# A change to a kernel

A Trainium2 kernel in raw Bass. Each change is traced through the code before it is run; then its result is given, and at the end why.

## The inputs

From the reference program:

~~~python
D_MODEL = 1024
BATCH = 1
SEQ = 256
DEPTH = 1
EPS = 1e-6
ROPE_THETA = 10000.0
Q_BLOCK = 128
A_HEADS = 8
A_HEAD_DIM = 64
A_WIDTH = A_HEADS * A_HEAD_DIM
MOBA_BLOCK = 256
MOBA_TOPK = 3
B_HEADS = 8
B_NOPE = 64
B_ROPE = 32
B_QK = B_NOPE + B_ROPE
B_V = 64
B_Q_RANK = 384
B_KV_RANK = 256
B_WIDTH = B_HEADS * B_V
D_FF = 4 * D_MODEL
IN_SPLITS = (A_WIDTH, A_WIDTH, A_WIDTH, B_Q_RANK, B_KV_RANK, B_ROPE, D_MODEL, D_MODEL)
IN_WIDTH = sum(IN_SPLITS)
kernel_name = "hybrid_gated_moba_mla_block"
_drawn_inputs = setup_inputs
def setup_inputs(seed: int = 0) -> dict:
    key = jax.random.key(seed)
    ks = jax.random.split(key, 15)
    def dense(k, fan_in, shape):
        return jax.random.normal(k, shape, jnp.float32) * fan_in ** -0.5
    def gain(k, shape):
        return 1.0 + 0.02 * jax.random.normal(k, shape, jnp.float32)
    return {
        "x": jax.random.normal(ks[0], (BATCH, SEQ, D_MODEL), jnp.float32),
        "g_mix": gain(ks[1], (DEPTH, D_MODEL)),
        "w_in": dense(ks[2], D_MODEL, (DEPTH, D_MODEL, IN_WIDTH)),
        "b_gate": 0.02 * jax.random.normal(ks[3], (DEPTH, 2, D_MODEL), jnp.float32),
        "g_cq": gain(ks[4], (DEPTH, B_Q_RANK)),
        "w_q_up": dense(ks[5], B_Q_RANK, (DEPTH, B_Q_RANK, B_HEADS * B_QK)),
        "g_ckv": gain(ks[6], (DEPTH, B_KV_RANK)),
        "w_kv_up": dense(ks[7], B_KV_RANK, (DEPTH, B_KV_RANK, B_HEADS * (B_NOPE + B_V))),
        "w_o_a": dense(ks[8], A_WIDTH, (DEPTH, A_WIDTH, D_MODEL)),
        "w_o_b": dense(ks[9], B_WIDTH, (DEPTH, B_WIDTH, D_MODEL)),
        "w_out": dense(ks[10], D_MODEL, (DEPTH, D_MODEL, D_MODEL)),
        "g_mlp": gain(ks[11], (DEPTH, D_MODEL)),
        "w_ff1": dense(ks[12], D_MODEL, (DEPTH, D_MODEL, D_FF)),
        "w_ff2": dense(ks[13], D_FF, (DEPTH, D_FF, D_MODEL)),
        "g_final": gain(ks[14], (D_MODEL,)),
    }
def setup_inputs(seed=0):
    import zlib
    import numpy as np
    out = dict(_drawn_inputs(seed))
    spreads = {}
    factors = {'g_mix': 8.0, 'b_gate': 8.0, 'g_cq': 8.0, 'g_ckv': 8.0, 'g_mlp': 9.054, 'g_final': 8.278}
    for name, (base, spread) in spreads.items():
        noise = np.random.default_rng([zlib.crc32(name.encode()), seed]).standard_normal(out[name].shape)
        drawn = base * np.exp(spread * noise) if base else spread * noise
        out[name] = jnp.asarray(drawn.astype(out[name].dtype))
    for name, factor in factors.items():
        out[name] = (out[name] * factor).astype(out[name].dtype)
    return out
~~~

## The kernel

This version passes the check below. Parts that the changes do not touch are left out, as marked.

~~~python
from contextlib import ExitStack
import numpy as np
import concourse.bass as bass
from concourse import mybir
F32 = mybir.dt.float32
F32R = mybir.dt.float32r
BF16 = mybir.dt.bfloat16
ALU = mybir.AluOpType
ACT = mybir.ActivationFunctionType
AX_X = mybir.AxisListType.X
P = 128
SEQ, D = 256, 1024
TT = SEQ // P
KT = D // P
A_HEADS, A_DIM = 8, 64
# ... lines 16 to 21 stand in the diff
ROPE_THETA = 10000.0
SCALE_A = float(A_DIM) ** -0.5
SCALE_B = float(B_QK) ** -0.5
MASKED = -3.0e38
ROOT_D = float(D) ** 0.5
QUART = 256
HALF = 512
COL_QA, COL_KA, COL_VA = 0, A_WIDTH, 2 * A_WIDTH
COL_CQ = 3 * A_WIDTH
COL_CKV = COL_CQ + Q_RANK
CKV_W = KV_RANK + B_ROPE
COL_GATE = COL_CKV + CKV_W
CQ, CKV, KA, QA, VA, QB0, QB1, KVB0, KVB1, GATE0 = range(10)
NGATE = 2 * D // HALF
CHUNKS = GATE0 + NGATE
SHAPE = {CQ: (Q_RANK, KT), CKV: (CKV_W, KT), KA: (HALF, KT), QA: (HALF, KT), VA: (HALF, KT),
         QB0: (4 * B_QK, 3), QB1: (4 * B_QK, 3), KVB0: (HALF, 2), KVB1: (HALF, 2)}
SHAPE.update({GATE0 + n: (HALF, KT) for n in range(NGATE)})
SLOTS = 4
SLOT_W = 2048
UNITS_OF = {}
_u = 0
for _c in range(CHUNKS):
    _n = 2 if SHAPE[_c][1] == KT else 1
# ... lines 46 to 48 left out
U_WO = _u
# ... lines 50 to 54 left out
GROUPS = [(path, t, range(h, h + (4 >> t))) for path in range(2) for t in range(TT)
# ... lines 56 to 61 left out
S_BANK = 4
S_HALF = HALF // 2
O_GROUP = [max(g for g in range(NG) if GROUPS[g][:2] == (path, t)) for path in range(2) for t in range(TT)]
T_BANK = (6, 4)
O_BANK = 7
QK_BANK = (7, 4, 5, 6)
# ... lines 68 to 82 left out
def rope_tables(dim):
    half = dim // 2
# ... lines 85 to 87 left out
    c = np.concatenate([cos, cos], axis=1).reshape(TT, P, dim).transpose(1, 0, 2)
    s = np.concatenate([-sin, sin], axis=1).reshape(TT, P, dim).transpose(1, 0, 2)
    return np.ascontiguousarray(np.stack([c, s], axis=1))
def hybrid_block(nc, x, g_mix, w_in, b_gate, g_cq, w_q_up, g_ckv, w_kv_up, w_o_a, w_o_b, w_out,
# ... lines 92 to 100 left out
    with ExitStack() as ctx:
        def sb(name, shape, dt):
            return ctx.enter_context(nc.sbuf_tensor(name, shape, dt))
        def sem(name):
            return ctx.enter_context(nc.semaphore(name))
# ... lines 106 to 113 left out
        qkT_b = sb("qkT_b", [P, 2, 8, SEQ], F32)
        rows = sb("rows", [P, 4, HALF], F32)
        prob = sb("prob", [P, 4, HALF], F32)
        k_rope = sb("k_rope", [P, TT, B_ROPE], F32)
        k_tmp = sb("k_tmp", [P, 2, B_ROPE], F32)
        tab_a = sb("tab_a", [P, 2, TT, A_DIM], F32)
        tab_b = sb("tab_b", [P, 2, TT, B_ROPE], F32)
# ... lines 121 to 134 left out
        with ExitStack() as mixer:
# ... lines 136 to 138 left out
            qkT_a = mixer.enter_context(nc.sbuf_tensor("qkT_a", [P, 2, 4, SEQ], F32))
# ... lines 140 to 143 left out
        ps = ctx.enter_context(nc.psum_tensor("ps", [P, 8, HALF], F32))
# ... lines 145 to 149 left out
        g_mlp_row = qkT_b[:, 1, 0:4, :].rearrange("p a b -> p (a b)")
        g_fin_row = qkT_b[:, 1, 4:8, :].rearrange("p a b -> p (a b)")
        oT_hi = lat_hi[:, :, :].rearrange("p (path k) s -> p path k s", path=2)
        oT_lo = lat_lo[:, :, :].rearrange("p (path k) s -> p path k s", path=2)
# ... lines 154 to 157 left out
        left_raw = [rows[:, 2 * p:2 * p + 2, :].rearrange("p a b -> p (a b)") for p in range(2)]
        p1_copy, v_sum, q_sum = t3_raw[:, 0, :], t3_raw[:, 1, :], t24_raw[:, 0, :]
        final_rows = qkT_b[:, 0, :, :].rearrange("p (t a) b -> p t (a b)", t=TT)
# ... lines 161 to 168 left out
        grow_landed = sem("grow_landed")
        first_landed = [sem(f"first_landed{u}") for u in range(2)]
        raw_landed = [sem(f"raw_landed{s}") for s in range(SLOTS)]
        out_stored = sem("out_stored")
        zeroed = sem("zeroed")
        const_ready = sem("const_ready")
        whi_ready = sem("whi_ready")
        wlo_ready = sem("wlo_ready")
        chunk_half = sem("chunk_half")
        w2_used = sem("w2_used")
        x_turned = sem("x_turned")
        xT_hi_done = sem("xT_hi_done")
        xT_lo_done = sem("xT_lo_done")
        chunk_done = sem("chunk_done")
        act_read = sem("act_read")
        ssq_done = sem("ssq_done")
        var_done = sem("var_done")
        rstd_done = sem("rstd_done")
        lat_rows = sem("lat_rows")
        latT = sem("latT")
        latT_hi = sem("latT_hi")
        latT_lo = sem("latT_lo")
        rope_part = sem("rope_part")
        rows_dve = sem("rows_dve")
        rows_act = sem("rows_act")
        krope_done = sem("krope_done")
        qk_turned = sem("qk_turned")
        qkT_ready = sem("qkT_ready")
        scored = sem("scored")
        max_ready = sem("max_ready")
        p_ready = sem("p_ready")
        p_turned = sem("p_turned")
        pT_ready = sem("pT_ready")
        pv_done = sem("pv_done")
        rrow_ready = sem("rrow_ready")
        p_scaled = sem("p_scaled")
        oT_hi_done = sem("oT_hi_done")
        oT_lo_done = sem("oT_lo_done")
        gate_lin = sem("gate_lin")
        gate_done = sem("gate_done")
        y_done = sem("y_done")
        m_part = sem("m_part")
        m_rows = sem("m_rows")
        m_turned = sem("m_turned")
        mT_hi = sem("mT_hi")
        mT_lo = sem("mT_lo")
        mix_done = sem("mix_done")
        res_done = sem("res_done")
        h_rows = sem("h_rows")
        h_turned = sem("h_turned")
        hT_hi = sem("hT_hi")
        hT_lo = sem("hT_lo")
# ... lines 221 to 247 left out
        fin_scaled = sem("fin_scaled")
        fin_gain = sem("fin_gain")
        fin_sum = sem("fin_sum")
        fin_ssq = sem("fin_ssq")
        fin_eps = sem("fin_eps")
        fin_rstd = sem("fin_rstd")
        gfin_ready = sem("gfin_ready")
        fin_rows = sem("fin_rows")
        fin_rows_act = sem("fin_rows_act")
        out_stored_act = sem("out_stored_act")
        ACT_READ = {CQ: (lat_rows, 2), CKV: (lat_rows, 4), VA: (act_read, 2), QB0: (rows_act, 2),
                    QB1: (rows_act, 4), KVB0: (rows_act, 6), KVB1: (rows_act, 8)}
        DVE_READ = {CKV: (krope_done, 2), KA: (rows_dve, 2), QA: (rows_dve, 4), QB0: (rows_dve, 6),
                    QB1: (rows_dve, 8)}
        DVE_READ.update({GATE0 + q: (gate_lin, TT * (q + 1)) for q in range(NGATE)})
        def used(u):
            for c in range(CHUNKS):
                first, n, _ = UNITS_OF[c]
                if first <= u < first + n:
                    if u < first + n - 1:
                        return chunk_half, 1 + sum(UNITS_OF[b][1] == 2 for b in range(c))
                    return chunk_done, TT * (c + 1)
            if u < U_OUT:
                return y_done, 4 + u - U_WO + 1
# ... lines 272 to 277 stand in the diff
            for c in range(CHUNKS):
                first, n, kts = UNITS_OF[c]
                if first <= u < first + n:
                    k0, w = (u - first) * kts, SHAPE[c][0]
                    if c in (QB0, QB1):
                        return w_q_v[:, :, (c - QB0) * w:(c - QB0 + 1) * w]
                    if c in (KVB0, KVB1):
                        return w_kv_v[:, :, (c - KVB0) * w:(c - KVB0 + 1) * w]
                    col = {CQ: COL_CQ, CKV: COL_CKV, KA: COL_KA, QA: COL_QA, VA: COL_VA}.get(
                        c, COL_GATE + (c - GATE0) * HALF)
                    return w_in_v[:, k0:k0 + kts, col:col + w]
            if u < U_OUT:
                n, path = divmod(u - U_WO, 2)
                return w_o_v[path][:, :, n * HALF:(n + 1) * HALF]
            n, k = divmod(u - U_OUT, 2)
            return w_out_v[:, 4 * k:4 * k + 4, n * HALF:(n + 1) * HALF]
        def unit_width(u):
            if u >= U_FF:
                return SLOT_W
            s = unit_source(u).shape
            return s[1] * s[2]
        block = ctx.enter_context(nc.Block())
        @block.sync
        def _(sp):
            def load_unit(u):
                s, src = u % SLOTS, unit_source(u)
                dst = raw[:, s, 0:unit_width(u)].rearrange("p (k n) -> p k n", k=src.shape[1])
                if u >= SLOTS:
                    sp.wait_ge(wlo_ready, 2 * (u - SLOTS) + 2)
                sp.dma_start(dst, src).then_inc(raw_landed[s], 16)
            def load_first(u, h):
                src = unit_source(u)
                dst = raw[:, u, 0:unit_width(u)].rearrange("p (k n) -> p k n", k=src.shape[1])
                k = slice(2 * h, 2 * h + 2)
                sp.dma_start(dst[:, k, :], src[:, k, :]).then_inc((first_landed[u], raw_landed[u])[h], 16)
# ... lines 313 to 371 left out
        def _(pool):
# ... lines 373 to 389 left out
            def inverse_root(src, dst, w, width, rest=EPS):
                pool.tensor_scalar(var[:, dst:dst + w], src, 1.0 / width, rest, ALU.mult,
# ... lines 392 to 394 left out
                pool.tensor_tensor(rstd[:, dst:dst + w], var[:, dst:dst + w], neg_half[:, 0:w],
# ... lines 396 to 398 left out
            def scaled(src, dst, factor):
                pool.tensor_scalar(rstd[:, dst:dst + TT], rstd[:, src:src + TT], factor, None,
# ... lines 401 to 451 left out
        def _(act):
            def copy(dst, src, scale=1.0):
                return nc.scalar.activation(dst, src, ACT.Copy, scale=scale)
            def high(u, h):
                s, w = u % SLOTS, unit_width(u) // 2
                if u < 2:
                    act.wait_ge((first_landed[u], raw_landed[u])[h], 16)
                elif h == 0:
                    act.wait_ge(raw_landed[s], 16 * (u // SLOTS + 1))
                    if u >= SLOTS:
                        act.wait_ge(*used(u - SLOTS))
                copy(whi[:, s, h * w:(h + 1) * w], raw[:, s, h * w:(h + 1) * w]).then_inc(whi_ready, 1)
            def high_unit(u):
                high(u, 0)
                high(u, 1)
            def squares(src, n, col, junk):
                nc.scalar.activation(junk, src, ACT.Square, accum_out=ssq[:, col:col + 1]).then_inc(ssq_done, 1)
            def chunk(c, t):
                act.wait_ge(chunk_done, TT * c + t + 1)
                return ps[:, 2 * (c % 2) + t, 0:SHAPE[c][0]]
            def qkT_copy(e):
                act.wait_ge(qk_turned, e + 1)
                bank = QK_BANK[e % 4]
                src = ps[:, bank, :].rearrange("p (b s) -> p b s", b=4)
                if e < 4:
                    which, t = 1 - e // 2, e % 2
# ... lines 478 to 489 stand in the diff
                    r = rstd[:, N_CKV + t:N_CKV + t + 1]
                    h = 4 * (c - KVB0)
                    copy(v_b[:, t, h * B_V:(h + 4) * B_V].rearrange("p (h n) -> p h n", h=4),
                         src[:, :, B_NOPE:B_NOPE + B_V], r)
                else:
# ... lines 495 to 501 stand in the diff
            act.dma_start(grow[:, :], g_mix[0].rearrange("(k p) -> k p", p=P)).then_inc(gmix_landed, 16)
            act.wait_ge(zeroed, 4)
            nc.scalar.activation(rrow[:, 0, 0:TT], neg_half[:, :], ACT.Exp)
            high(0, 0)
            act.wait_ge(gains_turned, 1)
            copy(gcol[:, 0:KT], ps[:, G_BANK, 0:KT]).then_inc(gcol_ready, 1)
            act.wait_ge(gcol_ready, 1)
            def x_high(k0, k1):
                for k in range(k0, k1):
                    if k % 2 == 0:
                        act.wait_ge(x_turned, k // 2 + 1)
                    copy(xT_hi[:, k, :], ps[:, 4 + k // 2, (k % 2) * SEQ:(k % 2 + 1) * SEQ],
                         gcol[:, k:k + 1]).then_inc(xT_hi_done, 1)
            x_high(0, 4)
            high(0, 1)
            high(1, 0)
            x_high(4, 8)
            high(1, 1)
            for i in range(len(X_PARTS)):
                act.wait_ge(x_landed[i], 16)
            for t in range(TT):
                squares(xs[:, t, :], D, N_MIX + t, rows[:, 2 * t:2 * t + 2, :].rearrange("p a b -> p (a b)"))
                high_unit(2 + t)
            high_unit(4)
            act.wait_ge(rstd_done, RSTD_MIX)
            for t in range(TT):
                copy(cq_rows[:, t, :], chunk(CQ, t), rstd[:, N_MIX + t:N_MIX + t + 1]).then_inc(lat_rows, 1)
            act.wait_ge(lat_rows, 2)
            for t in range(TT):
                squares(cq_rows[:, t, :], Q_RANK, N_CQ + t, prob[:, 2 + t, 0:Q_RANK])
            high_unit(5)
            high_unit(6)
            for t in range(TT):
                copy(ckv_rows[:, t, :], chunk(CKV, t)[:, 0:KV_RANK],
                     rstd[:, N_MIX + t:N_MIX + t + 1]).then_inc(lat_rows, 1)
            act.wait_ge(lat_rows, 4)
            for t in range(TT):
                squares(ckv_rows[:, t, :], KV_RANK, N_CKV + t, prob[:, 2 + t, 0:KV_RANK])
            high_unit(7)
            act.wait_ge(gains_turned, 2)
            copy(gcol[:, KT:KT + 5], ps[:, GLAT_BANK, 0:5]).then_inc(gcol_ready, 1)
            act.wait_ge(gcol_ready, 2)
            for k in range(5):
                if k % 2 == 0:
                    act.wait_ge(latT, k // 2 + 1)
                copy(lat_hi[:, k, :], ps[:, 4 + k // 2, (k % 2) * SEQ:(k % 2 + 1) * SEQ],
# ... lines 548 to 557 left out
            for t in range(TT):
                copy(v_a[:, t, :], chunk(VA, t), rstd[:, N_MIX + t:N_MIX + t + 1]).then_inc(act_read, 1)
# ... lines 560 to 566 left out
            up_both(KVB0)
# ... lines 568 to 570 left out
            def exps(g):
                path, t, heads = GROUPS[g]
                keys = P * (t + 1)
# ... lines 574 to 576 left out
                for i, h in enumerate(heads):
                    col = g % 2 * S_HALF + i // 2 * keys
                    e = nc.scalar.activation(prob[:, g % 2, i * keys:(i + 1) * keys],
                                             ps[:, S_BANK + i % 2, col:col + keys], ACT.Exp,
                                             bias=negmax[:, g, i:i + 1],
                                             accum_out=rowsum[:, 2 * path + t, h:h + 1])
# ... lines 583 to 589 left out
            def oT_high(j):
                path, t = divmod(j, 2)
                act.wait_ge(pv_done, O_GROUP[j] + 1)
                copy(oT_hi[:, path, :, t * P:(t + 1) * P],
                     ps[:, O_BANK, :].rearrange("p (b s) -> p b s", b=4)).then_inc(oT_hi_done, 1)
            def pT_copy(g):
# ... lines 596 to 598 left out
                copy(prob[:, 2 + g % 2, :], ps[:, T_BANK[g % 2], :]).then_inc(pT_ready, 1)
            up_both(KVB1)
# ... lines 601 to 621 left out
            def turned_high(j, done, ready, t, half, scale=1.0):
                act.wait_ge(done, j + 1)
                copy(xT_hi[:, 4 * half:4 * half + 4, t * P:(t + 1) * P],
# ... lines 625 to 634 left out
            def res_squares(i, done, col):
                act.wait_ge(done, i + 1)
                t, n = divmod(i, 2)
                squares(xs[:, t, n * HALF:(n + 1) * HALF], HALF, col + i, prob[:, i, :])
# ... lines 639 to 651 left out
            def relu(c, p):
                act.wait_ge(u_done, c * 2 + p + 1)
                nc.scalar.activation(prob[:, p, :], ps[:, 4 + p, :], ACT.Relu).then_inc(u_act, 1)
# ... lines 655 to 658 left out
            def high_w1(c, p):
                s, w = ff_landed(c, p), SLOT_W // 2
                act.wait_ge(u_done, c * 2 + p - 1)
                for h in range(2):
                    copy(whi[:, s, h * w:(h + 1) * w], raw[:, s, h * w:(h + 1) * w]).then_inc(w1_hi, 1)
            def high_blocks(c, p):
                s, w = ff_landed(c, 2 + p), SLOT_W // 2
                act.wait_ge(w2_used, c * 2 + p - 1)
                copy(whi[:, s, w:], raw[:, s, w:]).then_inc(w2_hi, 1)
                act.wait_ge(t1_summed[p], c * 16)
                copy(whi[:, s, 0:w], raw[:, s, 0:w]).then_inc(w2_hi, 1)
            def high_t24(c, p):
                act.wait_ge(t24_ready, c * 2 + p - 1)
                copy(t24_hi[p], t24_raw[:, :, :].rearrange("p a b -> p (a b)")).then_inc(w2_hi, 1)
            def high_t3(c, p):
                act.wait_ge(t3_summed[p], c * 16)
                copy(t3_hi[p], t3_raw[:, p, :]).then_inc(w2_hi, 1)
            def high_last(p):
                s, w = ff_landed(FAST, 2 + p), SLOT_W // 2
                act.wait_ge(w2_used, FAST * 2 + p - 1)
                for h in range(2):
                    copy(whi[:, s, h * w:(h + 1) * w], raw[:, s, h * w:(h + 1) * w]).then_inc(last_hi, 1)
            def relu_square(c, p):
                act.wait_ge(u_done, c * 2 + p + 1)
                nc.scalar.activation(prob[:, p, :], ps[:, U_BANK, :], ACT.Relu).then_inc(u_act, 1)
                act.wait_ge(u_act, c * 2 + p + 1)
                nc.scalar.activation(rows[:, 2 * p + 1, :], prob[:, p, :], ACT.Square).then_inc(u_sq, 1)
            def lefts_high(c, p):
                act.wait_ge(w2_used, c * 2 + p - 1)
                act.wait_ge(s_part, c * 6 + 3 * p - 3)
                copy(left_hi_of[p][:, 0:LEFTS], left_raw[p][:, 0:LEFTS]).then_inc(left_hi, 1)
            def u_high(p):
                act.wait_ge(u_sq, FAST * 2 + p + 1)
                act.wait_ge(w2_used, FAST * 2 + p - 1)
                copy(left_hi_of[p][:, HALF:], left_raw[p][:, HALF:]).then_inc(uT_hi_done, 1)
# ... lines 694 to 717 left out
            copy(lat_hi[:, 0:4, 0:P], ps[:, 6, :].rearrange("p (b s) -> p b s", b=4)).then_inc(uT_hi_done, 1)
# ... lines 719 to 723 left out
            copy(lat_hi[:, 0:4, P:2 * P], ps[:, 7, :].rearrange("p (b s) -> p b s", b=4)).then_inc(uT_hi_done, 1)
# ... lines 725 to 735 left out
            copy(p1_copy, ps[:, P1, :]).then_inc(p1_read, 1)
# ... lines 737 to 739 left out
            def final_act(t, n):
# ... lines 741 to 746 left out
                copy(final_rows[:, t, cols], final_rows[:, t, cols],
                     rstd[:, N_FIN + t:N_FIN + t + 1]).then_inc(fin_rows_act, 1)
            res_squares(0, fin_res, SSQ_FIN)
            res_squares(1, fin_res, SSQ_FIN)
            final_act(0, 0)
            res_squares(2, fin_res, SSQ_FIN)
            act.wait_ge(ssq_done, 13)
            nc.scalar.activation(var[:, 10:11], ssq[:, SSQ_FIN + 2:SSQ_FIN + 3], ACT.Copy,
                                 bias=D * EPS).then_inc(fin_eps, 1)
            act.wait_ge(fin_res, 4)
            squares(xs[:, 1, HALF:HALF + QUART], QUART, SSQ_FIN + 3, prob[:, 3, 0:QUART])
            final_act(0, 1)
            final_act(1, 0)
            act.wait_ge(fin_rows_act, 3)
            act.dma_start(out_v[:, 1, 0:HALF], final_rows[:, 1, 0:HALF]).then_inc(out_stored_act, 16)
        @block.vector
        def _(dve):
            def low(u, h):
                s, w = u % SLOTS, unit_width(u) // 2
                dve.wait_ge(whi_ready, 2 * u + h + 1)
                nc.vector.tensor_tensor(wlo[:, s, h * w:(h + 1) * w], raw[:, s, h * w:(h + 1) * w],
                                        whi[:, s, h * w:(h + 1) * w].bitcast(F32),
                                        ALU.subtract).then_inc(wlo_ready, 1)
            def low_unit(u):
                low(u, 0)
                low(u, 1)
            def chunk(c, t):
# ... lines 774 to 780 stand in the diff
                shape = dict(h=heads)
                a = tmp_a.rearrange("p (h n) -> p h n", **shape)
                b = tmp_b.rearrange("p (h n) -> p h n", **shape)
                cos, sin = bcast(tab[:, 0, t, :], heads), bcast(tab[:, 1, t, :], heads)
                nc.vector.scalar_tensor_tensor(out=a, in0=src, scalar=r, in1=cos, op0=ALU.mult, op1=ALU.mult)
                nc.vector.scalar_tensor_tensor(out=b[:, :, 0:half], in0=src[:, :, half:dim], scalar=r,
                                               in1=sin[:, :, 0:half], op0=ALU.mult, op1=ALU.mult)
                nc.vector.scalar_tensor_tensor(out=b[:, :, half:dim], in0=src[:, :, 0:half], scalar=r,
                                               in1=sin[:, :, half:dim], op0=ALU.mult,
# ... lines 790 to 795 stand in the diff
                    src = chunk(c, t).rearrange("p (h n) -> p h n", h=A_HEADS)
                    col = (N_MIX if c == KA else R_QA) + t
                    slot = 2 * (c - KA) + t
                    rotate(src, rows[:, slot, :].rearrange("p (h n) -> p h n", h=A_HEADS), tab_a, t,
                           rstd[:, col:col + 1], A_HEADS, A_DIM, prob[:, 0, :],
                           prob[:, 1, :], rows_dve, slot)
            def rotate_qb(c):
                for t in range(TT):
# ... lines 804 to 817 stand in the diff
            dve.wait_ge(gcol_ready, 1)
            def x_low(k0, k1):
                for k in range(k0, k1):
                    dve.wait_ge(xT_hi_done, k // 2 * 2 + 2)
                    nc.vector.scalar_tensor_tensor(out=xT_lo[:, k, :],
                                                   in0=ps[:, 4 + k // 2, (k % 2) * SEQ:(k % 2 + 1) * SEQ],
                                                   scalar=gcol[:, k:k + 1], in1=xT_hi[:, k, :].bitcast(F32),
                                                   op0=ALU.mult, op1=ALU.subtract).then_inc(xT_lo_done, 1)
            x_low(0, 4)
            low(0, 1)
            low(1, 0)
            x_low(4, 8)
            low(1, 1)
            for u in range(2, 7):
                low_unit(u)
            dve.wait_ge(tab_landed, 32)
            dve.wait_ge(rstd_done, RSTD_MIX)
            for t in range(TT):
                dve.wait_ge(lat_rows, 3 + t)
                rotate(chunk(CKV, t)[:, KV_RANK:CKV_W].rearrange("p (h n) -> p h n", h=1),
                       k_rope[:, t:t + 1, :], tab_b, t, rstd[:, N_MIX + t:N_MIX + t + 1], 1, B_ROPE,
                       k_tmp[:, 0, :], k_tmp[:, 1, :], krope_done, t)
            low_unit(7)
            dve.wait_ge(gcol_ready, 2)
            for k in range(5):
                dve.wait_ge(latT_hi, min(k // 2 * 2 + 2, 5))
                nc.vector.scalar_tensor_tensor(out=lat_lo[:, k, :],
                                               in0=ps[:, 4 + k // 2, (k % 2) * SEQ:(k % 2 + 1) * SEQ],
                                               scalar=gcol[:, KT + k:KT + k + 1],
                                               in1=lat_hi[:, k, :].bitcast(F32),
                                               op0=ALU.mult, op1=ALU.subtract).then_inc(latT_lo, 1)
            low_unit(8)
            rotate_a(KA)
            low_unit(9)
            low_unit(10)
            dve.wait_ge(rstd_done, RSTD_QA)
            rotate_a(QA)
            low_unit(11)
            low_unit(12)
            low_unit(13)
            dve.wait_ge(rstd_done, RSTD_QB)
            rotate_qb(QB0)
            low_unit(14)
# ... lines 861 to 867 stand in the diff
                n = len(heads)
                top = negmax[:, 2 * pair:2 * pair + 2, 0:n]
                dve.wait_ge(scored, pair + 1)
                nc.vector.tensor_reduce(top.rearrange("p g (j b) -> p b (g j)", b=2) if n == 4 else
                                        top.rearrange("p g b -> p b g"),
                                        ps[:, S_BANK:S_BANK + 2, :].rearrange("p b (j k) -> p b j k", j=n),
                                        AX_X, ALU.max, negate=True).then_inc(max_ready, 1)
            def p_scale(g):
                path, t, heads = GROUPS[g]
                keys, n = P * (t + 1), len(heads)
                r = rrow[:, 2 * path + t, heads[0]:heads[0] + n]
                dve.wait_ge(p_ready, g + 1)
                nc.vector.reciprocal(r, rowsum[:, 2 * path + t, heads[0]:heads[0] + n]).then_inc(rrow_ready, 1)
                dve.wait_ge(rrow_ready, g + 1)
                p = prob[:, g % 2, :].rearrange("p (h k) -> p h k", h=n)
                nc.vector.tensor_tensor(p, p, r.unsqueeze(2).broadcast_to([P, n, keys]),
                                        ALU.mult).then_inc(p_scaled, 1)
            def oT_low(j):
                path, t = divmod(j, 2)
                dve.wait_ge(oT_hi_done, j + 1)
                nc.vector.tensor_tensor(oT_lo[:, path, :, t * P:(t + 1) * P],
                                        ps[:, O_BANK, :].rearrange("p (b s) -> p b s", b=4),
                                        oT_hi[:, path, :, t * P:(t + 1) * P].bitcast(F32),
                                        ALU.subtract).then_inc(oT_lo_done, 1)
            def gate_rows(q):
                for t in range(TT):
                    g = gates[:, t, q * HALF:(q + 1) * HALF]
# ... lines 895 to 901 stand in the diff
                if 2 * pair - 1 in O_GROUP:
                    oT_low(O_GROUP.index(2 * pair - 1))
                p_scale(2 * pair)
                p_scale(2 * pair + 1)
                low_unit(U_GATE + AHEAD + 1 + pair)
                if pair % 2 == 1:
                    if pair == 1:
                        dve.wait_ge(bias_landed, 32)
                    gate_rows(pair // 2)
            oT_low(3)
            low_unit(U_GATE + AHEAD + 1 + PAIRS)
            gate_rows(NGATE - 1)
            def gated(i):
                t, n = divmod(i, 2)
                if i:
                    dve.wait_ge(m_rows, i)
                for path in range(2):
                    q = 2 * path + n
                    dve.wait_ge(gate_done, TT * q + t + 1)
                    dve.wait_ge(y_done, 2 * i + path + 1)
                    m = nc.vector.scalar_tensor_tensor(out=prob[:, path, :],
                                                       in0=gates[:, t, q * HALF:(q + 1) * HALF],
                                                       scalar=1.0, in1=ps[:, Y_BANK[i] + path, :],
                                                       op0=ALU.add, op1=ALU.mult)
                m.then_inc(m_part, 1)
                dve.wait_ge(m_part, i + 1)
                nc.vector.tensor_tensor(rows[:, i, :], prob[:, 0, :], prob[:, 1, :], ALU.add)\
# ... lines 929 to 949 left out
            def residual(i, done, ready):
                t, n = divmod(i, 2)
                dve.wait_ge(done, i + 1)
                xr = xs[:, t, n * HALF:(n + 1) * HALF]
                nc.vector.tensor_tensor(xr, ps[:, ROW_BANK[i], :], xr, ALU.add).then_inc(ready, 1)
            def h_norm(t):
# ... lines 956 to 959 left out
                nc.vector.scalar_tensor_tensor(out=rows[:, 2 * t:2 * t + 2, :].rearrange("p a b -> p (a b)"),
# ... lines 961 to 1023 left out
            def left_sums(c, p):
# ... lines 1025 to 1027 left out
                nc.vector.tensor_tensor(r[:, S3:S1 + 1, :], r[:, A11:A22 + 1:2, :], bcast(r[:, A21, :], 2),
# ... lines 1029 to 1074 left out
            def square(c, p):
                dve.wait_ge(u_act, c * 2 + p + 1)
                nc.vector.scalar_tensor_tensor(out=prob[:, 2 + p, :], in0=ps[:, 4 + p, :], scalar=0.0,
                                               in1=prob[:, p, :], op0=ALU.max, op1=ALU.mult)\
# ... lines 1079 to 1149 left out
            nc.vector.scalar_tensor_tensor(out=prob[:, 0, 0:QUART], in0=tail, scalar=1.0, in1=tail,
# ... lines 1151 to 1161 left out
        def _(pe):
            def product(dst, a_hi, a_lo, b_hi, b_lo, start, stop):
                nc.tensor.matmul(dst, a_hi, b_hi, start=start, stop=False)
                nc.tensor.matmul(dst, a_hi, b_lo, start=False, stop=False)
                return nc.tensor.matmul(dst, a_lo, b_hi, start=False, stop=stop)
            def turn(bank, srcs, width, done):
                for b, src in enumerate(srcs):
                    m = nc.tensor.transpose(ps[0:width, bank, b * P:(b + 1) * P], src, ident[:, :])
                m.then_inc(done, 1)
            def blocks(ap, w=P):
                return [ap[:, b * w:(b + 1) * w] for b in range(4)]
            def proj(c, k):
                first, n, kts = UNITS_OF[c]
                w, kn = SHAPE[c]
                u = first + k // kts
                if k % kts == 0:
                    pe.wait_ge(wlo_ready, 2 * u + (1 if kts % 2 == 0 else 2))
                elif kts % 2 == 0 and k % kts == kts // 2:
                    pe.wait_ge(wlo_ready, 2 * u + 2)
                if k == 0 and c - 2 in ACT_READ:
                    pe.wait_ge(*ACT_READ[c - 2])
                if k == 0 and c - 2 in DVE_READ:
                    pe.wait_ge(*DVE_READ[c - 2])
                up = QB0 <= c <= KVB1
                a_hi, a_lo, k0 = (lat_hi, lat_lo, 0 if c < KVB0 else 3) if up else (xT_hi, xT_lo, 0)
                for t in range(TT):
                    m = product(ps[:, 2 * (c % 2) + t, 0:w],
                                a_hi[:, k0 + k, t * P:(t + 1) * P], a_lo[:, k0 + k, t * P:(t + 1) * P],
                                whi[:, u % SLOTS, k % kts * w:(k % kts + 1) * w],
                                wlo[:, u % SLOTS, k % kts * w:(k % kts + 1) * w],
                                k == 0, k == kn - 1)
                    if k == kn - 1:
                        m.then_inc(chunk_done, 1)
                if k % kts == kts - 1 and k < kn - 1:
                    m.then_inc(chunk_half, 1)
            def proj_all(c, start=0, end=None):
                for k in range(start, SHAPE[c][1] if end is None else end):
# ... lines 1199 to 1209 stand in the diff
                pe.wait_ge(lat_rows, 4)
                tiles = [cq_rows[:, :, k * P:(k + 1) * P] for k in range(3)] + \
                        [ckv_rows[:, :, k * P:(k + 1) * P] for k in range(2)]
                turn(4, [tiles[k][:, t, :] for k in (0, 1) for t in range(TT)], P, latT)
                turn(5, [tiles[k][:, t, :] for k in (2, 3) for t in range(TT)], P, latT)
                turn(6, [tiles[k][:, t, :] for k in (4,) for t in range(TT)], P, latT)
            pe.wait_ge(warm_ready, 1)
            for _ in range(WARM_UP):
                nc.tensor.matmul(ps[:, 0, 0:P], warm[:, :], warm[:, :], start=True, stop=True)
            def turn_x(b):
                turn(4 + b, [xs[:, t, k * P:(k + 1) * P] for k in (2 * b, 2 * b + 1) for t in range(TT)],
                     P, x_turned)
            pe.wait_ge(const_ready, 3)
            pe.wait_ge(gmix_landed, 16)
            nc.tensor.transpose(ps[:, G_BANK, 0:KT], grow[:, :], ident[0:KT, 0:KT]).then_inc(gains_turned, 1)
            for b in range(2):
                pe.wait_ge(x_landed[b], 16)
                turn_x(b)
            for _ in range(REWARM):
                nc.tensor.matmul(ps[:, 0, 0:P], warm[:, :], warm[:, :], start=True, stop=True)
            for k in range(KT):
                if k == 3:
                    pe.wait_ge(x_landed[2], 16)
# ... lines 1233 to 1252 left out
            proj_all(QB0)
            proj_all(QB1)
            turn_qk(4)
            turn_qk(5)
            proj_all(KVB0)
            turn_qk(6)
            turn_qk(7)
            proj_all(KVB1)
            def masks(pair):
                t = GROUPS[2 * pair][1]
                keys = P * (t + 1)
                if pair == 0:
                    pe.wait_ge(qkT_ready, 11)
                else:
                    pe.wait_ge(pT_ready, 2 * pair)
                n = HALF // keys
                for b in range(2):
                    dst = ps[:, S_BANK + b, :].rearrange("p (j k) -> p j k", j=n)[:, :, t * P:keys]
                    nc.tensor.matmul(dst, ident_h[:, :], bcast(causal[:, :], n), start=True, stop=False,
                                     skip_group_check=True)
            def scores(pair):
                path, t, _ = GROUPS[2 * pair]
                keys = P * (t + 1)
# ... lines 1276 to 1290 stand in the diff
                if g == 0:
                    pe.wait_ge(qkT_ready, 12)
                elif g % 2 == 0:
                    pe.wait_ge(pT_ready, g - 1)
                turn(T_BANK[g % 2], blocks(prob[:, g % 2, :]), P, p_turned)
            def values(g):
                path, t, heads = GROUPS[g]
                pe.wait_ge(pT_ready, g + 1)
                if g == 0:
                    pe.wait_ge(act_read, 2)
                if g == NG // 2:
                    pe.wait_ge(rows_act, 8)
                if g - 1 in O_GROUP:
                    pe.wait_ge(oT_lo_done, O_GROUP.index(g - 1) + 1)
                v = (v_a, v_b)[path]
                for i in range(0, len(heads), 2):
                    for kb in range(t + 1):
                        for j in (i, i + 1):
                            h, b = heads[j], j * (t + 1) + kb
                            m = nc.tensor.matmul(ps[h % 2 * 64:h % 2 * 64 + 64, O_BANK, h // 2 * P:(h // 2 + 1) * P],
                                                 v[:, kb, h * 64:(h + 1) * 64],
                                                 prob[:, 2 + g % 2, b * P:(b + 1) * P],
                                                 start=(kb == 0), stop=(kb == t))
                m.then_inc(pv_done, 1)
            for slot in range(NGATE * KT):
                if slot in (1, 2):
                    turn_qk(6 + 2 * slot)
                    turn_qk(7 + 2 * slot)
                if slot in SCORE_SLOT:
                    masks(SCORE_SLOT.index(slot))
                if slot in VALUE_SLOT:
                    g = 2 * VALUE_SLOT.index(slot)
                    values(g)
                    values(g + 1)
                if slot in SCORE_SLOT:
                    scores(SCORE_SLOT.index(slot))
                if slot in TURN_SLOT:
                    g = 2 * TURN_SLOT.index(slot)
                    turn_p(g)
                    turn_p(g + 1)
                proj(GATE0 + slot // KT, slot % KT)
            def mixer_out(i):
                t, n = divmod(i, 2)
                for path in range(2):
                    u = U_WO + 2 * n + path
                    if t == 0:
                        pe.wait_ge(wlo_ready, 2 * u + 2)
                    if path == 0:
# ... lines 1339 to 1345 left out
                    for k in range(4):
                        m = product(ps[:, Y_BANK[i] + path, :], oT_hi[:, path, k, t * P:(t + 1) * P],
                                    oT_lo[:, path, k, t * P:(t + 1) * P],
# ... lines 1349 to 1351 left out
            def turn_m(i):
# ... lines 1353 to 1355 left out
                turn(4 + i, blocks(rows[:, i, :]), P, m_turned)
# ... lines 1357 to 1383 left out
            def turn_h(t):
                pe.wait_ge(h_rows, t + 1)
                for half in range(2):
                    turn(4 + 2 * t + half, blocks(rows[:, 2 * t + half, :]), P, h_turned)
            turn_h(0)
            out_proj(3, 0, KT)
            def mlp_in(p):
                s = (U_FF + p) % SLOTS
                four = ps[:, U_BANK, :].rearrange("p (b s) -> p b s", b=4)
                for f, dst in enumerate((four[:, 0:4:3, :], four[:, 1:3, :])):
                    for k in range(KT):
                        w = slice(k * 256 + f * P, k * 256 + (f + 1) * P)
                        h_hi, h_lo = (h[:, k, :].rearrange("p (t s) -> p t s", t=TT) for h in (xT_hi, xT_lo))
                        m = product(dst, whi[:, s, w], wlo[:, s, w], h_hi, h_lo, k == 0, k == KT - 1)
# ... lines 1398 to 1455 left out
            def turn_u(t):
                pe.wait_ge(u_sq, t + 1)
                turn(6 + t, blocks(prob[:, 2 + t, :]), P, u_turned)
# ... lines 1459 to 1513 left out
def kernel(**inputs):
# ... lines 1515 to 1519 left out
    given += [("rope_a", rope_tables(A_DIM)), ("rope_b", rope_tables(B_ROPE))]
# ... lines 1521 to 1524 left out
    for i, (shape, dtype) in enumerate(_OUTS):
# ... lines 1526 to 1530 left out
~~~

## The check

Each version is built for the chip and then run in the instruction-level simulator with its race detector on. The run must end, and the outputs must be finite and agree with the reference within bounds. A version can fail by a data race, a semaphore race, a deadlock, NaN or inf, wrong values, a read of memory that it has not written, or a refusal by the build. The simulator fills memory that was never written with NaN and refuses most reads of bytes that still belong to an earlier tile.

## Change 1, to the kernel above

~~~diff
--- before.py
+++ after.py
@@ -16,6 +16,7 @@
 A_WIDTH = A_HEADS * A_DIM
 B_HEADS, B_NOPE, B_ROPE, B_V = 8, 64, 32, 64
 B_QK = B_NOPE + B_ROPE
+NOPE_4, ROPE_4 = 4 * B_NOPE, 4 * B_ROPE
 Q_RANK, KV_RANK = 384, 256
 D_FF = 4 * D
 EPS = 1e-6
@@ -272,6 +273,8 @@
             if u < U_FF:
                 return mix_done, 3 + (u - U_OUT) // 2
             return (u_done, 2) if u < U_FF + 2 else (w2_used, u - U_FF - 1)
+        def turned_blocks(e):
+            return 2 if e >= 10 else 3
         def bcast(ap, n):
             return ap.unsqueeze(1).broadcast_to([P, n, ap.shape[-1]])
         def unit_source(u):
@@ -478,12 +481,13 @@
                     copy(qkT_a[:, which, :, t * P:(t + 1) * P], src).then_inc(qkT_ready, 1)
                 else:
                     which, c, t = (e - 4) // 4, (e - 4) % 4 // 2, e % 2
-                    copy(qkT_b[0:B_QK, which, 4 * c:4 * c + 4, t * P:(t + 1) * P],
-                         src[0:B_QK, :, :]).then_inc(qkT_ready, 1)
+                    n = turned_blocks(e)
+                    copy(qkT_b[:, which, 3 * c:3 * c + n, t * P:(t + 1) * P],
+                         src[:, 0:n, :]).then_inc(qkT_ready, 1)
             def up_rows(c, t):
                 src = chunk(c, t).rearrange("p (h n) -> p h n", h=4)
                 slot = 2 * ((c - QB0) % 2) + t
-                dst = rows[:, slot, 0:4 * B_QK].rearrange("p (h n) -> p h n", h=4)
+                dst = rows[:, slot, 0:NOPE_4].rearrange("p (h n) -> p h n", h=4)
                 if c >= KVB0:
                     act.wait_ge(qk_turned, 4 + 2 * (c - KVB0) + t + 1)
                     act.wait_ge(rstd_done, RSTD_CKV)
@@ -495,7 +499,7 @@
                     act.wait_ge(qk_turned, 2 * (c - QB0) + t + 1)
                     act.wait_ge(rstd_done, RSTD_QB)
                     r = rstd[:, R_QB + t:R_QB + t + 1]
-                copy(dst[:, :, 0:B_NOPE], src[:, :, 0:B_NOPE], r).then_inc(rows_act, 1)
+                copy(dst, src[:, :, 0:B_NOPE], r).then_inc(rows_act, 1)
             def up_both(c):
                 up_rows(c, 0)
                 up_rows(c, 1)
@@ -774,7 +778,7 @@
                 dve.wait_ge(chunk_done, TT * c + t + 1)
                 return ps[:, 2 * (c % 2) + t, 0:SHAPE[c][0]]
             n_rot = [0]
-            def rotate(src, dst, tab, t, r, heads, dim, tmp_a, tmp_b, done, before):
+            def rotate(src, dst, tab, t, r, heads, dim, tmp_a, tmp_b, done, before, parity=False):
                 if before:
                     dve.wait_ge(done, before)
                 half = dim // 2
@@ -790,6 +794,8 @@
                                                op1=ALU.mult).then_inc(rope_part, 1)
                 n_rot[0] += 1
                 dve.wait_ge(rope_part, n_rot[0])
+                if parity:
+                    a, b = (x.rearrange("p (e o) n -> p e o n", o=2) for x in (a, b))
                 nc.vector.tensor_tensor(dst, a, b, ALU.add).then_inc(done, 1)
             def rotate_a(c):
                 for t in range(TT):
@@ -804,14 +810,13 @@
                     src = chunk(c, t).rearrange("p (h n) -> p h n", h=4)[:, :, B_NOPE:B_QK]
                     slot = 2 * (c - QB0) + t
                     dve.wait_ge(rows_act, slot + 1)
-                    dst = rows[:, slot, 0:4 * B_QK].rearrange("p (h n) -> p h n", h=4)[:, :, B_NOPE:B_QK]
+                    dst = rows[:, slot, NOPE_4:NOPE_4 + ROPE_4].rearrange("p (o e n) -> p e o n", o=2, e=2)
                     rotate(src, dst, tab_b, t, rstd[:, R_QB + t:R_QB + t + 1], 4, B_ROPE,
-                           prob[:, 0, 0:4 * B_ROPE], prob[:, 1, 0:4 * B_ROPE], rows_dve, 4 + slot)
-            def spread_kb(c):
+                           prob[:, 0, 0:ROPE_4], prob[:, 1, 0:ROPE_4], rows_dve, 4 + slot, parity=True)
+            def spread_kb():
                 for t in range(TT):
-                    slot = 2 * (c - KVB0) + t
-                    dve.wait_ge(qk_turned, 4 + slot + 1)
-                    dst = rows[:, slot, 0:4 * B_QK].rearrange("p (h n) -> p h n", h=4)[:, :, B_NOPE:B_QK]
+                    dve.wait_ge(qk_turned, 4 + t + 1)
+                    dst = rows[:, t, NOPE_4:NOPE_4 + ROPE_4].rearrange("p (h n) -> p h n", h=4)
                     nc.vector.tensor_copy(dst, bcast(k_rope[:, t, :], 4)).then_inc(rows_dve, 1)
             nc.vector.memset(warm[:, :], 0.0).then_inc(warm_ready, 1)
             low(0, 0)
@@ -861,7 +866,7 @@
             rotate_qb(QB1)
             low_unit(15)
             dve.wait_ge(krope_done, 2)
-            spread_kb(KVB0)
+            spread_kb()
             low_unit(16)
             def row_max(pair):
                 heads = GROUPS[2 * pair][2]
@@ -895,7 +900,6 @@
                     nc.vector.scalar_tensor_tensor(out=g, in0=chunk(GATE0 + q, t),
                                                    scalar=rstd[:, N_MIX + t:N_MIX + t + 1], in1=g,
                                                    op0=ALU.mult, op1=ALU.add).then_inc(gate_lin, 1)
-            spread_kb(KVB1)
             low_unit(U_GATE + AHEAD)
             for pair in range(PAIRS):
                 row_max(pair)
@@ -1199,11 +1203,12 @@
                     proj(c, k)
             def turn_qk(e):
                 slot = e % 4
-                pe.wait_ge(rows_dve, e + 1)
+                if e < 10:
+                    pe.wait_ge(rows_dve, e + 1)
                 if e >= 4:
                     pe.wait_ge(rows_act, e - 4 + 1)
                     pe.wait_ge(qkT_ready, e - 3)
-                    turn(QK_BANK[e % 4], blocks(rows[:, slot, 0:4 * B_QK], B_QK), B_QK, qk_turned)
+                    turn(QK_BANK[e % 4], blocks(rows[:, slot, :])[0:turned_blocks(e)], P, qk_turned)
                 else:
                     turn(QK_BANK[e % 4], blocks(rows[:, slot, :]), P, qk_turned)
             def turn_latents():
@@ -1276,15 +1281,23 @@
                 heads = [h for g in (2 * pair, 2 * pair + 1) for h in GROUPS[g][2]]
                 if pair == NG // 4:
                     pe.wait_ge(qkT_ready, 12)
-                for i, h in enumerate(heads):
+                def score(h, q, k, stop):
+                    i = h - heads[0]
                     dst = ps[:, S_BANK + i % 2, i // 2 * keys:(i // 2 + 1) * keys]
-                    if path == 0:
-                        b = h % 2 * A_DIM
-                        q, k = (qkT_a[b:b + A_DIM, w, h // 2, :] for w in range(2))
-                    else:
-                        q, k = (qkT_b[0:B_QK, w, h, :] for w in range(2))
-                    m = nc.tensor.matmul(dst, q[:, t * P:(t + 1) * P], k[:, 0:keys], start=False, stop=True,
-                                         skip_group_check=True)
+                    return nc.tensor.matmul(dst, q[:, t * P:(t + 1) * P], k[:, 0:keys], start=False, stop=stop,
+                                            skip_group_check=True)
+                for two in range(heads[0], heads[-1], 2):
+                    for h in (two, two + 1):
+                        b = h % 2 * B_NOPE
+                        if path == 0:
+                            q, k = (qkT_a[b:b + A_DIM, w, h // 2, :] for w in range(2))
+                        else:
+                            q, k = (qkT_b[b:b + B_NOPE, w, 3 * (h // 4) + h % 4 // 2, :] for w in range(2))
+                        m = score(h, q, k, path == 0)
+                    if path:
+                        for h in (two, two + 1):
+                            b = B_ROPE * (2 * (h % 2) + h % 4 // 2)
+                            m = score(h, qkT_b[b:b + B_ROPE, 0, 3 * (h // 4) + 2, :], qkT_b[b:b + B_ROPE, 1, 2, :], True)
                 m.then_inc(scored, 1)
             def turn_p(g):
                 pe.wait_ge(p_scaled, g + 1)
~~~

### Trace

1. The diff in order.
   - `NOPE_4, ROPE_4` = 256, 128.
   - `turned_blocks(e)`: 2 for e ≥ 10, else 3.
   - `qkT_copy`: for e ≥ 4 writes `qkT_b[:, which, 3*c:3*c+n, ...]` on 128 partitions.
   - `up_rows`: the four nope parts become contiguous in `rows[:, slot, 0:256]`.
   - `rotate`: gains `parity`, which re-views `a` and `b` before the last add.
   - `rotate_qb`: its destination is now `rows[:, slot, 256:384]`, viewed with o=2, e=2.
   - `spread_kb`: KVB0 only, slots 0 and 1; the second call goes.
   - `turn_qk`: the `rows_dve` wait is skipped for e ≥ 10; blocks are 128 wide.
   - `scores`: for path 1, a K=64 nope matmul per head, then a K=32 rope matmul.

2. `rows` layout against the turned blocks. Columns 0:128 hold the nope of local heads 0 and 1, 128:256 that of 2 and 3, and 256:384 four ropes of 32. `blocks(rows[:, slot, :])` cuts 128-wide pieces, and `[0:3]` or `[0:2]` picks the written ones. After the turn, nope of head h sits in block h%4//2 at partition h%2*64. `scores` reads `b = h % 2 * B_NOPE` and `3 * (h // 4) + h % 4 // 2`, which gives head 0 (0, block 0), head 3 (64, block 1) and head 7 (64, block 4). These match.

3. Block indices in `qkT_b`, whose third dimension is 8. For e=4,5: which 0, c 0, blocks 0:3. For e=6,7: blocks 3:6. For e=8,9: which 1, blocks 0:3. For e=10,11: which 1, blocks 3:5. Rope of k is read only at `qkT_b[..., 1, 2, :]`, written by e=8,9. Rope of q is at block 2 or 5, both written. Nothing unwritten is read, and 5 is within 8.

4. Semaphore counts. `rows_dve` gets 2+2 from `rotate_a`, 2+2 from `rotate_qb` and 2 from `spread_kb()`, so 10. `turn_qk(9)` waits for 10. For e=10 and 11 there is no wait on 11 or 12, as `if e < 10` says. Is a needed order lost? Those turns read `rows[:, 2..3, 0:256]`, written by `up_rows(KVB1, t)`, and `pe.wait_ge(rows_act, e - 4 + 1)` asks for 7 and 8, exactly its increments. No DVE bytes are read there, so the removed wait guarded nothing still in use.

5. Reuse of slots. `spread_kb` writes slot t after `qk_turned` 5+t, that is after turn 4+t has read that slot. `up_rows(KVB1, t)` writes slot 2+t and waits `qk_turned` 4+2+t+1 = 7+t, after turn 6+t. The target bank of turn e was last read by copy e-4, and `qkT_ready, e - 3` covers it. Those overwrites are all ordered.

6. PSUM accumulation in `scores`. `masks` issues `start=True` over each of banks 4 and 5, which clears the whole bank's written bits and sets those of the masked columns. Nope with `start=False` overwrites or adds, and sets the bits; rope then adds. That is the has_written behaviour the Trainium skill's PSUM page states. The loop `range(heads[0], heads[-1], 2)` gives 0, 2, 4, 6 for t=0 and 0, 2 or 4, 6 for t=1; `i = h - heads[0]` keeps column `i // 2 * keys` below 512.

7. Row tiles sharing a bank. The PSUM page says that TensorE writes from different row tiles into one bank × quadrant collide. Even heads go to bank 4: nope on rows 0:64, rope at partitions 0 (h%4=0) or 32 (h%4=2). Odd heads go to bank 5: nope on rows 64:128, rope at 64 or 96. Within bank 4 the order is nope h0 (0:64), rope h0 (0:32), nope h2 (0:64), rope h2 (32:64): each neighbour pair shares rows, so no two disjoint row tiles stand side by side. Bank 5 is the same, 64 higher. Operands start at 0, 32, 64 or 96 on both sides, which is legal.

8. `scored` is incremented by the last `m`, the rope matmul of the last odd head. The TensorE page says matmuls complete in program order, so the earlier even-head writes are finished too.

9. Does the q rope land where step 7's offsets read it? `scores` uses `b = B_ROPE * (2 * (h % 2) + h % 4 // 2)`: head 0 at 0, head 1 at 64, head 2 at 32, head 3 at 96.
   The writer: `a` starts as `"p (h n) -> p h n"`, indexed by head. With `parity`, `"p (e o) n -> p e o n"` makes element [i, j] head 2i+j.
   With the destination read as `"p (o e n) -> p o e n"`, o=2, e=2, element [i, j] would lie at offset 64i + 32j.
   `tensor_tensor(dst, a, b, ALU.add)` pairs by position, not by letter. Both shapes are [128, 2, 2, 32], so nothing refuses it. Head 2i+j would then land at 32·(2i+j): head 0 at 0, head 1 at 32, head 2 at 64, head 3 at 96.
   The two views would then cancel and no permutation would take place; the parity order needs the destination's axes as e, o, n.

10. Consequence. On that reading the rope matmul for head 1 would read partitions 64:96 holding head 2's q rope, and head 2 would read 32:64 holding head 1's. Heads 5 and 6 would be swapped likewise through c=1. Does k compensate? `spread_kb` copies one shared `k_rope` into all four places, so it is the same for every head and corrects nothing. The nope parts use the right heads.

11. Size of the error. `g_cq` and `g_mix` are scaled by 8, so q rope and k rope entries are around 8. A 32-term product has a spread of about 64·5.7 ≈ 360, or about 37 after `SCALE_B`. Taking another head's term rearranges the softmax of four of the eight B heads in nearly every row. The values stay finite, since the row maximum is still subtracted.

12. Weighing. Waits, banks, bounds and operand starts close on printed lines. The fault in step 9 would be deterministic on every schedule. The forecast is a complete run with finite outputs that differ from the reference, because the q rope of heads 1 and 2 (and 5 and 6) is exchanged.

Verdict before the run: it gives wrong values (chance of passing: 3 in 100).

### Result

The version failed with a data race.

~~~text
PsumBankConflict: PSUM bank conflict (core 0): PE WRITE(ps) and the earlier PE WRITE(ps) both use PSUM bank 4, partitions 0-31, and nothing orders them: the earlier instruction is PE instruction #575 and engine PE is only synchronized with PE instructions through #556. PSUM collision: two Tensor Engine matmuls from different row tiles (stationary operands at SBUF partitions 0 and 32, tiling mode 32x128) write the same PSUM bank quadrant (partitions 0-127 and 0-127) without ordering. The PE array runs different row tiles of one tiling mode concurrently; on trn2 this is NRT error 1004 (PSUM_COLLISION) at 4 or more fp32 columns per matmul and silently wrong sums at 1-2 columns.
Prior Instruction I-2299 :  PE Matmult out=[dt.float32@ps_set+2048:[[4096, 128], [1, 128]]] in=[dt.float32@qkT_b_set+2560:[[4096, 32], [1, 128]], dt.float32@qkT_b_set+512:[[4096, 32], [1, 128]]] start_tensor_calc=False stop_tensor_calc=True tile_size=(32, 128) tile_position=(0, 0) 
Current Instruction I-2303 :  PE Matmult out=[dt.float32@ps_set+2176:[[4096, 128], [1, 128]]] in=[dt.float32@qkT_b_set+133632:[[4096, 32], [1, 128]], dt.float32@qkT_b_set+131584:[[4096, 32], [1, 128]]] start_tensor_calc=False stop_tensor_calc=True tile_size=(32, 128) tile_position=(32, 0) 
~~~

## Trying a fix

The message names two rope matmuls of pair 3. Prior I-2299 is head 0: SBUF partition 0, bank 4 column 0 (offset 2048). Current I-2303 is head 2: partition 32 (133632 = 32·4096 + 2560), column 128. Step 7 looked only at neighbours. The head 2 nope between them has another tiling mode and the checker does not take it as ordering them, so tiles (0, 0) and (32, 0) of mode 32x128 count as unordered. Bank 5 repeats this at 64 and 96, and head 4 after head 2 brings it again. The `b = B_ROPE * ...` line set it off. A repair that keeps these row tiles and banks must complete each couple of rope matmuls before the next couple's. A counted wait after the nopes supplies that and keeps the packed layout with three turned blocks, where moving the ropes would need a fourth.

~~~diff
--- before.py
+++ after.py
@@ -197,4 +197,5 @@
         qkT_ready = sem("qkT_ready")
         scored = sem("scored")
+        rope_scored = sem("rope_scored")
         max_ready = sem("max_ready")
         p_ready = sem("p_ready")
@@ -1276,4 +1277,5 @@
                     nc.tensor.matmul(dst, ident_h[:, :], bcast(causal[:, :], n), start=True, stop=False,
                                      skip_group_check=True)
+            n_rope = [0]
             def scores(pair):
                 path, t, _ = GROUPS[2 * pair]
@@ -1296,7 +1298,12 @@
                         m = score(h, q, k, path == 0)
                     if path:
+                        if two > heads[0]:
+                            pe.wait_ge(rope_scored, n_rope[0])
                         for h in (two, two + 1):
                             b = B_ROPE * (2 * (h % 2) + h % 4 // 2)
                             m = score(h, qkT_b[b:b + B_ROPE, 0, 3 * (h // 4) + 2, :], qkT_b[b:b + B_ROPE, 1, 2, :], True)
+                        if two + 1 < heads[-1]:
+                            m.then_inc(rope_scored, 1)
+                            n_rope[0] += 1
                 m.then_inc(scored, 1)
             def turn_p(g):
~~~

The wait counts reach 3, 4 and 5 over the three path 1 pairs, each met by an earlier matmul of the same queue, so no deadlock arises. Across pairs, `pT_ready` in `masks` already follows `scored`. The patch adds one semaphore. The larger risk is the head order of q rope that step 9 disputes: the race stopped the run before any value was compared, so a mismatch there would show now. Chance of passing: 66 in 100.

The patched version passed the check.

The run confirms that the counted wait ends the conflict and that no deadlock follows. The try's remark that `pT_ready` follows `scored` across pairs rests partly on lines left out above, among them those of `exps` and `pT_copy`. It also answers the forecast's larger risk: with `rotate_qb` untouched, the values agree within the bounds of the check. The patch cures the fault and keeps the packed layout; the patched version was not run on a chip. The wait also holds everything queued behind it on the Tensor Engine.

## Why change 1 failed

The deciding rule is in the message and on the Trainium skill's PSUM page: different row tiles of one tiling mode may not write one bank × quadrant unordered. The checker does not take a matmul of another mode between them as ordering them.

Before the change, each path 1 score was one matmul with `qkT_b[0:B_QK, w, h, :]`, which starts at partition 0 for every head, so no second row tile existed.

The collision itself is real on trn2 by that page. Whether nope 2, which overlaps both tiles' rows, keeps this pair apart on a chip was not run.

The trace in hindsight. Step 7 cited the right rule, listed the right tiles, then closed with "no two disjoint row tiles stand side by side". It assumed that an intervening matmul sharing rows with both orders them. The rule speaks of different row tiles writing one bank, not of neighbours in the queue. Its own list, "rope h0 (0:32)" and "rope h2 (32:64)" in bank 4, was the finding. Step 8's completion order does not help either: the TensorE page lets row tiles overlap in time while ending in order. Step 12 then counted the banks as closed and forecast a complete run; both fall with step 7.

Steps 9 to 11 claim swapped q ropes. The patched version leaves `rotate_qb`, `parity` and the offsets in `scores` unchanged, and its values agree with the reference. So step 12's forecast of outputs that fail against the reference is not borne out. The printed views do not read as step 9 reads them: the destination in `rotate_qb` is `"p (o e n) -> p e o n"`, so element [i, j] lies at offset 32i + 64j, and heads 0 to 3 land at 0, 64, 32 and 96, where `scores` reads them.

To carry over. When matmuls are split by K into row tiles, list for each PSUM bank × quadrant the start partition and tile size of every matmul that writes it with no wait on an earlier one's completion between them, and compare all pairs of one tiling mode, not only neighbours in the queue.
